# A change to a kernel

A Trainium2 kernel in Tile for eight cores. Each change is traced through the code before it is run; then its result is given, and at the end why.

## The inputs

From the reference program:

~~~python
D_MODEL = 1024
BATCH = 1
SEQ = 1024
DEPTH = 1
EPS = 1e-6
SSM_WIDTH = 512
SSM_GROUP = 16
SSM_GROUPS = SSM_WIDTH // SSM_GROUP
SSM_STATE = 64
DT_MIN = 1e-3
DT_MAX = 1e-1
NSA_HEADS = 8
NSA_KV_HEADS = 2
GQA_RATIO = NSA_HEADS // NSA_KV_HEADS
HEAD_DIM = 64
NSA_WIDTH = NSA_HEADS * HEAD_DIM
KV_WIDTH = NSA_KV_HEADS * HEAD_DIM
CMP_LEN = 32
CMP_STRIDE = 16
CMP_HIDDEN = 256
SLC_LEN = 64
N_SEL = 16
N_LOCAL = 2
WINDOW = 512
Q_BLOCK = 128
BIG = 1e4
REL_BUCKETS = 32
REL_MAX_DIST = 128
D_FF = -(-8 * D_MODEL // (3 * 256)) * 256
IN_SIZES = [SSM_WIDTH, NSA_WIDTH] + [KV_WIDTH] * 6 + [3 * NSA_HEADS, 2 * D_MODEL]
IN_COLS = sum(IN_SIZES)
IN_SPLITS = [int(v) for v in np.cumsum(IN_SIZES)[:-1]]
kernel_name = "hybrid_s5_nsa_gated_block"
~~~

The reference program's inputs, by name, type and shape, before any split over the cores:

~~~text
x: bfloat16 [1, 1024, 1024]
norm_mix_g: bfloat16 [1, 1024]
w_in: bfloat16 [1, 1024, 3864]
ssm_a_re: bfloat16 [1, 32, 64]
ssm_a_im: bfloat16 [1, 32, 64]
ssm_log_dt: bfloat16 [1, 32]
ssm_b_re: bfloat16 [1, 32, 64, 16]
ssm_b_im: bfloat16 [1, 32, 64, 16]
ssm_c_re: bfloat16 [1, 32, 16, 64]
ssm_c_im: bfloat16 [1, 32, 16, 64]
ssm_d: bfloat16 [1, 512]
ssm_w_glu: bfloat16 [1, 512, 512]
w_up_ssm: bfloat16 [1, 512, 1024]
cmp_pos_k: bfloat16 [1, 32, 64]
cmp_pos_v: bfloat16 [1, 32, 64]
cmp_w1_k: bfloat16 [1, 2048, 256]
cmp_w2_k: bfloat16 [1, 256, 64]
cmp_w1_v: bfloat16 [1, 2048, 256]
cmp_w2_v: bfloat16 [1, 256, 64]
rel_bias: bfloat16 [32, 8]
w_up_nsa: bfloat16 [1, 512, 1024]
w_out: bfloat16 [1, 1024, 1024]
norm_ffn_g: bfloat16 [1, 1024]
w_ffn_gate: bfloat16 [1, 1024, 2816]
w_ffn_up: bfloat16 [1, 1024, 2816]
w_ffn_down: bfloat16 [1, 2816, 1024]
norm_final_g: bfloat16 [1024]
~~~

## The kernel

This version passes the check below. Parts that the changes do not touch are left out, as marked.

~~~python
import math
import numpy as np
import ml_dtypes
import concourse.bass as bass
from concourse import mybir
BF = mybir.dt.bfloat16
F32 = mybir.dt.float32
AF = mybir.ActivationFunctionType
OP = mybir.AluOpType
AX = mybir.AxisListType
NEG = -1e30
TWO_PI = 2.0 * math.pi
MAGIC = 12582912.0
EPS = 1e-6
GROUPS = [list(range(8))]
SBUF_BYTES = 207 * 1024
S5_BYTES = 52 * 1024
def input_shard_spec():
    a = ("core_a", "core_b", "hbm")
    return {
        "x": (None, a, None),
        "ssm_a_re": (None, a, None),
# ... lines 23 to 33 left out
def _bucket(d):
    n = np.maximum(d, 0)
    nf = np.maximum(n, 1).astype(np.float32)
    large = 16 + (np.log(nf / np.float32(16)) / np.float32(math.log(128 / 16)) * np.float32(16)).astype(np.int32)
    large = np.minimum(large, 31)
    return np.where(n < 16, n, large)
def _onehot(d):
    oh = np.zeros((33, d.size), np.float32)
    b = _bucket(d)
    ok = d >= 0
    oh[b[ok], np.nonzero(ok)[0]] += 1.0
    oh[31, ok] -= 1.0
    oh[32, ~ok] = 1.0
    return oh
def _bf(a):
    return np.ascontiguousarray(a).astype(ml_dtypes.bfloat16)
def kernel(tc, ins, outs):
    nc = tc.nc
    V, S, P, T, D = nc.vector, nc.scalar, nc.gpsimd, nc.tensor, nc.sync
# ... lines 53 to 56 left out
    b_, c_ = ar // 16, ar % 16
# ... lines 58 to 79 left out
    with (
        tc.sbuf_pool(name="all", bufs=1) as kp,
        tc.tile_pool(name="dram", bufs=1, space=bass.MemoryType.DRAM) as dp,
        tc.psum_pool(name="psb", bufs=2) as pb,
        tc.psum_pool(name="pss", bufs=4) as pss,
    ):
        def big(nm):
            return pb.tile([128, 1024], F32, name=nm, tag="big")
        def sm(nm, dt=F32):
            return pss.tile([128, 512 if dt == F32 else 1024], dt, name=nm, tag="sm")
        plan = {"phase": 0.0, "s5": 0.0}
        arenas = {"main": (0, SBUF_BYTES - S5_BYTES, []), "s5": (SBUF_BYTES - S5_BYTES, SBUF_BYTES, [])}
        def room(shape, dt, arena="main"):
            lo_, hi_, tiles = arenas[arena]
            n = int(np.prod(shape[1:])) * (4 if dt == F32 else 2)
            n = (n + 31) // 32 * 32
            at = lo_
            for lo, hi in sorted((o, o + s_) for o, s_, e_ in tiles if e_ >= plan["s5" if arena == "s5" else "phase"]) + [(hi_, hi_)]:
                if lo - at >= n:
                    return at, n
                at = max(at, hi)
            return None, n
        def sb(shape, dt, nm, end=9, arena="main"):
            off, n = room(shape, dt, arena)
            assert off is not None, (nm, n, plan["phase"])
            arenas[arena][2].append((off, n, end))
            return kp.tile(shape, dt, name=nm, offset=off, tag="at_" + nm, bufs=1)
        def phase(p):
            plan["phase"] = p
        x = sb([128, 1024], BF, "x")
        kk = sb([128, 8, 3, 128], BF, "kk")
# ... lines 111 to 113 left out
        hg = sb([128, 8, 64], BF, "hg")
        z = sb([128, 8, 64], BF, "z")
        oall = sb([128, 8, 64], BF, "oall")
        with tc.collective(replica_groups=GROUPS, shared_outs=[t_[:] for t_ in (kk, vv, qq, uq, hg, z, oall)], sems=7) as cc:
            sems = list(cc.sems)
            def exchange(dst, src, **pattern):
                sem = sems.pop(0)
                inc = cc.remote_dma_broadcast_einops(dst, src, remote_sem=sem, **pattern)
                cc.wait_inc(sem, inc, acquire=[dst])
            def a2a(dst, src, pattern):
                exchange(dst, src, rearrange=pattern)
# ... lines 125 to 127 left out
            def bulk(out, in_, depth=2, after=None):
                d_ = D.dma_start(out=out, in_=in_)
                if after is not None:
                    tc.add_manual_dep(d_.ins, after.ins.name, mybir.DependencyInfo(mybir.DependencyClass.Sync, mybir.DependencyReason.DATA), reason="bulk start")
                if len(chain) >= depth:
                    tc.add_manual_dep(d_.ins, chain[-depth].ins.name, mybir.DependencyInfo(mybir.DependencyClass.Sync, mybir.DependencyReason.DATA), reason="bulk chain")
                chain.append(d_)
# ... lines 135 to 150 left out
            CC = sb([64, 256], BF, "CC", 3.9)
# ... lines 152 to 165 left out
            Bx = sb([128, 4, 16], BF, "Bx", 3.9)
            bre = ins["ssm_b_re"][0].rearrange("g p c -> p g c")
            bim = ins["ssm_b_im"][0].rearrange("g p c -> p g c")
            P.dma_start(out=Bs[0:64], in_=bre)
            P.dma_start(out=Bs[64:128], in_=bim)
# ... lines 171 to 173 left out
            V.memset(tab[:], NEG)
            P.dma_start(out=tab[0:32, :], in_=ins["rel_bias"][:, :])
            oht = sb([33, 752], BF, "oht", 0)
            D.dma_start(out=oht[:], in_=d_oh[:, :])
# ... lines 178 to 183 left out
            post = sb([32, 128], BF, "post", 3.9)
            D.dma_start(out=post[:, 0:64], in_=ins["cmp_pos_k"][0])
            D.dma_start(out=post[:, 64:128], in_=ins["cmp_pos_v"][0])
            dvec = sb([128, 4], BF, "dvec", 3.9)
            mhalf = sb([128, 1], F32, "mhalf")
            V.memset(mhalf[:], -0.5)
            warm = sb([128, 1], F32, "warm")
            S.activation(warm[:], mhalf[:], AF.Exp)
            hpi = sb([128, 1], F32, "hpi", 4, arena="s5")
            V.memset(hpi[:], 0.5 * math.pi)
            w2m = sb([128, 8, 192], BF, "w2m", 4)
            P.memset(w2m[:], 0.0)
            vct = sb([128, 2, 64], BF, "vct", 4)
            P.memset(vct[:], 0.0)
            kct = sb([128, 64], BF, "kct", 4)
            P.memset(kct[:], 0.0)
            hx = sb([128, 64], F32, "hx", 1)
            P.memset(hx[:], 0.0)
            fz = sb([128, 128], BF, "fz", 4)
            P.memset(fz[:], 0.0)
            P.memset(fz[32:33, :], NEG)
            Gc = sb([128, 4, 129], BF, "Gc", 4, arena="s5")
            Gs = sb([128, 4, 129], BF, "Gs", 4, arena="s5")
            P.memset(Gc[:, :, 0:1], 0.0)
            P.memset(Gs[:, :, 0:1], 0.0)
            def rstd_of(src, nm, junk):
                ss = sb([128, 1], F32, "ss_" + nm)
                S.activation(junk, src, AF.Square, accum_out=ss[:])
                ms = sb([128, 1], F32, "ms_" + nm)
                V.tensor_scalar(ms[:], ss[:], 1.0 / 1024, EPS, OP.mult, OP.add)
                r = sb([128, 1], F32, "r_" + nm)
                P.tensor_tensor(r[:], ms[:], mhalf[:], OP.pow)
                return r
            wselt = sb([64, 4, 240], BF, "wselt", 4)
            D.dma_start(out=wselt[:], in_=d_w[0:64, :].rearrange("p (g c) -> p g c", g=4))
            w1bd = sb([128, 32, 128], BF, "w1bd", 1)
            P.memset(w1bd[0:64, :, 64:128], 0.0)
            P.memset(w1bd[64:128, :, 0:64], 0.0)
            for t, nm in enumerate(["cmp_w1_k", "cmp_w1_v"]):
                D.dma_start(out=w1bd[64 * t:64 * t + 64, :, 64 * t:64 * t + 64], in_=ins[nm][0].rearrange("(l d) h -> d l h", d=64))
            w2r = sb([128, 4, 64], BF, "w2r", 1)
            for t, nm in enumerate(["cmp_w2_k", "cmp_w2_v"]):
                D.dma_start(out=w2r[64 * t:64 * t + 64], in_=ins[nm][0].rearrange("(r h) d -> h r d", h=64))
            for b in range(8):
                D.dma_start(out=dvec[16 * b:16 * b + 16, :], in_=ins["ssm_d"][0].rearrange("(g c) -> c g", g=4))
            gsel = sb([128, 2], F32, "gsel", 1)
            d_gs = nc.inline_tensor(np.concatenate([np.tile(np.array([[1.0, 0.0]], np.float32), (4 * 128, 1)),
                                                    np.tile(np.array([[0.0, 1.0]], np.float32), (4 * 128, 1))]), name="c_gsel")
            pid = D.partition_id()
            D.dma_start(out=gsel[:], in_=d_gs[bass.ds(pid * 128, 128), :])
            wgu, wdt = {}, {}
            wgr = ins["w_ffn_gate"][0].rearrange("(p k) n -> p k n", k=8)
            wur = ins["w_ffn_up"][0].rearrange("(p k) n -> p k n", k=8)
            wdr = ins["w_ffn_down"][0].rearrange("(m p) n -> p m n", p=128)
            def ffn_tile(shape, nm, end):
                for arena in ("main", "s5"):
                    if (arena == "main" or plan["phase"] > 4) and room(shape, BF, arena)[0] is not None:
                        return sb(shape, BF, nm, end, arena)
                return None
            def ffn_loads():
                for c in range(11):
                    if c not in wgu:
                        t_ = ffn_tile([128, 2, 8, 256], "wgu%d" % c, 6.005 + 0.01 * c)
                        if t_ is None:
                            return
                        wgu[c] = t_
                        bulk(t_[:, 0], wgr[:, :, 256 * c:256 * c + 256])
                        bulk(t_[:, 1], wur[:, :, 256 * c:256 * c + 256])
                for c in range(11):
                    if c not in wdt:
                        t_ = ffn_tile([128, 2, 1024], "wd%d" % c, 6.505 + 0.01 * c)
                        if t_ is None:
                            return
                        wdt[c] = t_
                        bulk(t_[:], wdr[:, 2 * c:2 * c + 2])
            def sf(shape, nm, dt=F32):
                return sb(shape, dt, nm, 4, arena="s5")
            s5v = {}
            def s5_setup():
                are, aim = lam[:, 0:4], lam[:, 4:8]
                sh3 = [128, 4, 16]
                def rnd(dst, src, E=V):
                    k_ = sf(list(dst.shape), "rk%d" % rnd.n)
                    rnd.n += 1
                    E.tensor_scalar(k_[:], src, MAGIC, None, OP.add)
                    E.tensor_scalar(k_[:], k_[:], MAGIC, None, OP.subtract)
                    E.tensor_tensor(dst, src, k_[:], OP.subtract)
# ... lines 271 to 285 left out
                tj = sf([128, 4, 128], "tj")
                P.tensor_tensor(tj[:], f8r[:].unsqueeze(2).to_broadcast([128, 4, 128]), jrow.unsqueeze(1).to_broadcast([128, 4, 128]), OP.mult)
                angj = sf([128, 2, 512], "angj")
                tjf = tj[:].rearrange("p g n -> p (g n)")
                rnd(angj[:, 0], tjf, E=P)
                mg = sf(sh3, "mg")
                V.tensor_tensor(mg[:], xx[:].unsqueeze(2).to_broadcast(sh3), ncst.unsqueeze(1).to_broadcast(sh3), OP.mult)
                S.activation(mg[:], mg[:], AF.Exp)
                tn = sf(sh3, "tn")
                V.tensor_tensor(tn[:], ft[:].unsqueeze(2).to_broadcast(sh3), ncst.unsqueeze(1).to_broadcast(sh3), OP.mult)
                ang = sf([128, 2, 64], "ang")
                rnd(ang[:, 0], tn[:].rearrange("p g n -> p (g n)"))
                yr = sf([128, 8], "yr")
                rnd(yr[:, 0:4], ft[:])
                V.tensor_scalar(yr[:, 4:8], yr[:, 0:4], 0.5, None, OP.mult)
                yield
                S.activation(ang[:, 1], ang[:, 0], AF.Abs)
                sn = sf([128, 2, 64], "sn")
                s1 = sf([128, 8], "s1")
                S.activation(sn[:, 0], ang[:, 0], AF.Sin, scale=TWO_PI)
                S.activation(sn[:, 1], ang[:, 1], AF.Sin, scale=-TWO_PI, bias=hpi[:])
                S.activation(s1[:], yr[:], AF.Sin, scale=TWO_PI)
                den = sf([128, 4], "den")
                t4 = sf([128, 4], "t4")
                V.tensor_tensor(den[:], are, are, OP.mult)
                V.tensor_tensor(t4[:], aim, aim, OP.mult)
                V.tensor_tensor(den[:], den[:], t4[:], OP.add)
                V.reciprocal(den[:], den[:])
                V.tensor_scalar(Bx[0:64].rearrange("p g c -> p (g c)"), Bx[0:64].rearrange("p g c -> p (g c)"), -1.0, None, OP.mult)
                yield
                R_ = sf(sh3, "R_", BF)
                I_ = sf(sh3, "I_", BF)
                V.tensor_tensor(R_[:], mg[:], sn[:, 1].rearrange("p (g n) -> p g n", g=4), OP.mult)
                V.tensor_tensor(I_[:], mg[:], sn[:, 0].rearrange("p (g n) -> p g n", g=4), OP.mult)
                yield
                cpl = [sf([128, 1024], "cpl%d" % b, BF) for b in range(2)]
                S.activation(angj[:, 1], angj[:, 0], AF.Abs)
                tjs = sf([128, 2, 512], "tjs")
                S.activation(tjs[:, 0], angj[:, 0], AF.Sin, scale=TWO_PI)
                S.activation(tjs[:, 1], angj[:, 1], AF.Sin, scale=-TWO_PI, bias=hpi[:])
                sinT, cosT = tjs[:, 0], tjs[:, 1]
                yield
                def cplx(nm, i0, n, a_, b_2, op):
                    o = sf([128, 4, n, 16], nm, BF)
                    sh = [128, 4, n, 16]
                    u1, u2 = (c_[:, 0:64 * n].rearrange("p (g n c) -> p g n c", g=4, n=n) for c_ in cpl)
                    V.tensor_tensor(u1, R_[:, :, i0:i0 + n].unsqueeze(3).to_broadcast(sh), a_[:].unsqueeze(2).to_broadcast(sh), OP.mult)
                    yield
                    V.tensor_tensor(u2, I_[:, :, i0:i0 + n].unsqueeze(3).to_broadcast(sh), b_2[:].unsqueeze(2).to_broadcast(sh), OP.mult)
                    yield
                    V.tensor_tensor(o[:], u1, u2, op)
                    yield
                    return o
                CB = yield from cplx("CB", 8, 8, Cb, Ca, OP.subtract)
                ex = mg[:, :, 8]
                em1 = sf([128, 4], "em1")
                cm1 = sf([128, 4], "cm1")
                nr = sf([128, 4], "nr")
                ni = sf([128, 4], "ni")
                qr = sf([128, 4], "qr")
                qi = sf([128, 4], "qi")
                t5 = sf([128, 4], "t5")
                V.scalar_tensor_tensor(em1[:], ex, 1.0, th[:], OP.add, OP.mult)
                V.scalar_tensor_tensor(cm1[:], s1[:, 4:8], -2.0, s1[:, 4:8], OP.mult, OP.mult)
                V.tensor_tensor(ni[:], ex, s1[:, 0:4], OP.mult)
                V.scalar_tensor_tensor(nr[:], cm1[:], 1.0, em1[:], OP.add, OP.mult)
                V.tensor_tensor(t4[:], ni[:], aim, OP.mult)
                V.tensor_tensor(nr[:], nr[:], cm1[:], OP.add)
                V.tensor_tensor(qi[:], ni[:], are, OP.mult)
                yield
                V.tensor_tensor(qr[:], nr[:], are, OP.mult)
                V.tensor_tensor(t5[:], nr[:], aim, OP.mult)
                V.tensor_tensor(qr[:], qr[:], t4[:], OP.add)
                V.tensor_tensor(qi[:], qi[:], t5[:], OP.subtract)
                V.tensor_tensor(qr[:], qr[:], den[:], OP.mult)
                V.tensor_tensor(qi[:], qi[:], den[:], OP.mult)
                yield
                qrb = qr[:].unsqueeze(2).to_broadcast(sh3)
                qib = qi[:].unsqueeze(2).to_broadcast(sh3)
                bs = sf(sh3, "bs", BF)
                bx = sf(sh3, "bx", BF)
                tb = [sf(sh3, "tb%d" % b) for b in range(4)]
                V.tensor_tensor(tb[0][:], Bs[:], qrb, OP.mult)
                V.tensor_tensor(tb[2][:], Bx[:], qrb, OP.mult)
                V.tensor_tensor(tb[1][:], Bx[:], qib, OP.mult)
                V.tensor_tensor(tb[3][:], Bs[:], qib, OP.mult)
                V.tensor_tensor(bs[:], tb[0][:], tb[1][:], OP.add)
                V.tensor_tensor(bx[:], tb[2][:], tb[3][:], OP.subtract)
                yield
                PB = yield from cplx("PB", 7, 8, bs, bx, OP.add)
                PBx = yield from cplx("PBx", 7, 8, bx, bs, OP.subtract)
                CA = yield from cplx("CA", 0, 16, Ca, Cb, OP.add)
                psp = sm("ps_pt", BF)
                PT = sf([128, 8, 128], "PT", BF)
                for g in range(4):
                    T.transpose(psp[:, 128 * g:128 * g + 128], PB[:, g].rearrange("p n c -> p (n c)"), ident)
                    T.transpose(psp[:, 512 + 128 * g:512 + 128 * g + 128], PBx[:, g].rearrange("p n c -> p (n c)"), ident)
                S.copy(PT[:].rearrange("p a b -> p (a b)"), psp[:])
                yield
                dv32 = sf([128, 4], "dv32")
                V.tensor_copy(dv32[:], dvec[:])
                yield
                dg = sf([128, 4, 128], "dg", BF)
                for g in range(4):
                    V.tensor_scalar(dg[:, g], ident, dv32[:, g:g + 1], None, OP.mult)
                psm = sm("ps_m")
                for g in range(4):
                    o = psm[:, 128 * g:128 * g + 128]
                    T.matmul(o, dg[:, g], adm, start=True, stop=False)
                    T.matmul(o, PB[:, g].rearrange("p n c -> p (n c)"), CA[:, g, 0:8].rearrange("p n c -> p (n c)"), start=False, stop=True)
                MT = sf([128, 4, 128], "MT", BF)
                V.tensor_tensor(MT[:], psm[:].rearrange("p (g m) -> p g m", g=4), mask.unsqueeze(1).to_broadcast([128, 4, 128]), OP.mult)
                yield
                rho = sf([128, 4, 128], "rho")
                S.copy(rho[:], mg[:, :, 15:16].to_broadcast([128, 4, 128]))
                V.memset(rho[:, :, 0:1], 0.0)
                yield
                s5v.update(PT=PT, MT=MT, rho=rho, CA=CA, CB=CB, cosT=cosT, sinT=sinT)
            def s5_run():
                PT, MT, rho, CA, CB, cosT, sinT = (s5v[n] for n in ("PT", "MT", "rho", "CA", "CB", "cosT", "sinT"))
                uqf = uq[:].rearrange("p r t -> p (r t)")
                uqs = uqf.rearrange("p (j s) -> p s j", s=8)
# ... lines 408 to 412 left out
                U = sf([128, 4, 128], "U", BF)
# ... lines 414 to 426 left out
                G = sf([128, 512], "G")
# ... lines 428 to 453 left out
            def s5_all():
                yield from s5_setup()
                yield from s5_run()
            fill = s5_all()
            def step(n):
                for _ in range(n):
                    if next(fill, "end") == "end":
                        return
            xn = sb([128, 1024], BF, "xn")
            xv = x[:].rearrange("t (p k) -> t k p", k=8)
            gmb = gmix[:].unsqueeze(2).to_broadcast([128, 8, 128])
            psx = sm("ps_xT", BF)
            psv = psx[:].rearrange("p (k t) -> p k t", k=8)
# ... lines 467 to 477 left out
            for hh in range(2):
                sl = slice(4 * hh, 4 * hh + 4)
                V.tensor_tensor(hlo[:, sl], prod[:, sl], hhi[:, sl], OP.subtract)
            ms1 = sb([128, 1], F32, "ms1")
            V.tensor_scalar(ms1[:], ss1[:], 1.0 / 1024, EPS, OP.mult, OP.add)
            r1 = sb([128, 1], F32, "r1")
            P.tensor_tensor(r1[:], ms1[:], mhalf[:], OP.pow)
# ... lines 485 to 488 left out
            T.transpose(psa[:, 64:128], CC[:, 0:128], ident[0:64, 0:64])
            T.transpose(psa[:, 128:192], CC[:, 128:256], ident[0:64, 0:64])
            lam = sb([128, 8], F32, "lam", 4, arena="s5")
            V.tensor_copy(lam[:], psa[:, 0:8])
            Ca = sb([128, 4, 16], BF, "Ca", 4, arena="s5")
            Cb = sb([128, 4, 16], BF, "Cb", 4, arena="s5")
            V.tensor_copy(Ca[:].rearrange("p g c -> p (g c)"), psa[:, 64:128])
            V.tensor_scalar(Ca[64:128].rearrange("p g c -> p (g c)"), psa[64:128, 64:128], -1.0, None, OP.mult)
            V.tensor_scalar(Cb[:].rearrange("p g c -> p (g c)"), psa[:, 128:192], -1.0, None, OP.mult)
            step(3)
            pkv1 = sm("ps_kv1")
            pkv2 = sm("ps_kv2")
            for k in range(8):
                T.matmul(pkv1[:, 0:512], hhi[:, k], wkv[:, k, 0:512], start=(k == 0), stop=False, skip_group_check=True)
                T.matmul(pkv2[:, 0:280], hhi[:, k], wkv[:, k, 512:792], start=(k == 0), stop=False, skip_group_check=True)
                T.matmul(pkv1[:, 256:384], hlo[:, k], wkv[:, k, 256:384], start=False, stop=(k == 7), skip_group_check=True)
                T.matmul(pkv2[:, 0:128], hlo[:, k], wkv[:, k, 512:640], start=False, stop=(k == 7), skip_group_check=True)
            psr = big("ps_tab")
            T.matmul(psr[0:1, 0:368], tab[:], oht[:, 0:368], start=True, stop=True)
            T.matmul(psr[0:1, 512:896], tab[:], oht[:, 368:752], start=True, stop=True)
            kx = [sb([128, 2, 128], BF, "kx%d" % t, 0) for t in range(3)]
            for t, pp, o_ in ((0, pkv1, 256), (1, pkv2, 0)):
                src = pp[:, o_:o_ + 128].rearrange("p (g c) -> p g c", g=2)
                V.tensor_scalar(kx[t][:, :, 0:64], src, r1[:], None, OP.mult)
                V.scalar_tensor_tensor(kx[t][:, :, 64:128], src, r1[:], kx[t][:, :, 0:64], OP.mult, OP.subtract)
            S.activation(kx[2][:].rearrange("p g (t c) -> p t g c", t=2), pkv1[:, 0:256].rearrange("p (t g c) -> p t g c", t=2, g=2), AF.Copy, scale=r1[:])
            rows = sb([1, 752], BF, "rows", 0)
            S.copy(rows[:, 0:368], psr[0:1, 0:368])
            S.copy(rows[:, 368:752], psr[0:1, 512:896])
            drow = dp.tile([1, 752], BF, name="drow")
# ... lines 519 to 524 left out
            def q_mm(ks):
                for k in ks:
                    for hl in range(2):
                        T.matmul(pq[:], (hhi, hlo)[hl][:, k], wq[:, k], start=(hl == 0 and k == 0), stop=(hl == 1 and k == 7))
# ... lines 529 to 540 left out
            for t, pp, o_ in ((0, pkv1, 384), (1, pkv2, 128)):
                src = pp[:, o_:o_ + 128].rearrange("p (g c) -> p g c", g=2).unsqueeze(2).to_broadcast([128, 2, 4, 64])
                dst = vsend[:, :, 64 * t:64 * t + 64].rearrange("p (g r) c -> p g r c", g=2)
                if t == 0:
                    V.tensor_scalar(dst, src, r1[:], None, OP.mult)
                else:
                    S.activation(dst, src, AF.Copy, scale=r1[:])
            V.tensor_scalar(vsend[:, :, 128:131], pkv2[:, 256:280].rearrange("p (s c) -> p s c", s=8), r1[:], None, OP.mult)
            a2a(vv[:], vsend[:], "R p S f -> S p R f")
# ... lines 550 to 552 left out
            V.tensor_scalar(qx[:, :, 0], pqv, r8[:], None, OP.mult)
            V.scalar_tensor_tensor(qx[:, :, 1], pqv, r8[:], qx[:, :, 0], OP.mult, OP.subtract)
            psq = sm("ps_qt", BF)
            for h in range(8):
# ... lines 557 to 563 left out
            for k in range(8):
                T.matmul(pu[:], hhi[:, k], wu_[:, k], start=(k == 0), stop=(k == 7))
            step(2)
            ux = sb([128, 512], BF, "ux", 0)
            V.tensor_scalar(ux[:], pu[:], r1[:], None, OP.mult)
            psut = sm("ps_ut", BF)
            for h in range(8):
                T.transpose(psut[0:64, 128 * h:128 * h + 128], ux[:, 64 * h:64 * h + 64], ident)
            usend = sb([64, 8, 128], BF, "usend", 0)
            psutv = psut[0:64, :].rearrange("p (s t) -> p s t", s=8)
            V.tensor_copy(usend[:, 0:4], psutv[:, 0:4])
            u_last = S.copy(usend[:, 4:8], psutv[:, 4:8])
            a2a(uq[:], usend[:], "R p S f -> S p R f")
            wbr = []
            for t in range(4):
                t_ = sb([128, 8, 512], BF, "wbr%d" % t, 4)
                for h in range(2):
                    bulk(t_[:, 4 * h:4 * h + 4], wr[:, 4 * h:4 * h + 4, 1816 + 512 * t:1816 + 512 * t + 512], after=u_last if t == 0 else None)
                wbr.append(t_)
            psp_ = sm("ps_pos", BF)
            T.transpose(psp_[:, 0:32], post[:], ident[0:32, 0:32])
            posT = sb([128, 32], BF, "posT", 1)
            V.tensor_copy(posT[:], psp_[:, 0:32])
            phase(1)
            psh = sm("ps_hb")
            for l in range(32):
                T.matmul(psh[:, 0:1], w1bd[:, l], posT[:, l:l + 1], start=(l == 0), stop=(l == 31))
            hb = sb([128, 1], F32, "hb", 1)
            V.tensor_copy(hb[:], psh[:, 0:1])
            psc = sm("ps_c")
            for l in range(32):
                T.matmul(psc[:, 64 * (l // 16):64 * (l // 16) + 64], w1bd[:, l], kk[:, :, 2, l % 16:128:16], start=(l % 16 == 0), stop=(l % 16 == 15))
            hx1 = sb([128, 64], F32, "hx1", 1)
            S.activation(hx1[:], psc[:, 0:64], AF.Identity, bias=hb[:])
            V.tensor_tensor(hx[:, 0:63], psc[:, 65:128], hx1[:, 0:63], OP.add)
            hy = sb([128, 64], F32, "hy", 1)
            V.tensor_tensor(hy[:], hx[:], hx[:], OP.mult)
            V.tensor_scalar(hy[:], hy[:], 0.044715, 1.0, OP.mult, OP.add)
            V.tensor_tensor(hy[:], hy[:], hx[:], OP.mult)
            S.activation(hy[:], hy[:], AF.Tanh, scale=math.sqrt(2.0 / math.pi))
            V.tensor_scalar(hx[:], hx[:], 0.5, None, OP.mult)
            hs = sb([128, 64], BF, "hs", 1)
            V.scalar_tensor_tensor(hs[:], hy[:], 1.0, hx[:], OP.add, OP.mult)
            exchange(hg[:], hs[:], repeat="R p f -> S p R f")
            for g in range(2):
                S.activation(w2m[0:64, 4 * g:4 * g + 4, 0:64], w2r[0:64], AF.Copy, scale=gsel[0:64, g:g + 1])
                S.activation(w2m[0:64, 4 * g:4 * g + 4, 64:128], w2r[0:64], AF.Copy, scale=gsel[0:64, g:g + 1])
                S.activation(w2m[64:128, 4 * g:4 * g + 4, 128:192], w2r[64:128], AF.Copy, scale=gsel[64:128, g:g + 1])
            phase(2)
            wglu = sb([128, 4, 512], BF, "wglu", 5)
            bulk(wglu[:], ins["ssm_w_glu"][0].rearrange("(k p) n -> p k n", p=128))
            wus = sb([128, 4, 1024], BF, "wus", 5)
            wun = sb([128, 4, 1024], BF, "wun", 5)
            wout = sb([128, 8, 1024], BF, "wout", 5)
            for t_, nm, n in ((wus, "w_up_ssm", 4), (wun, "w_up_nsa", 4), (wout, "w_out", 8)):
                v_ = ins[nm][0].rearrange("(k p) n -> p k n", p=128)
                for k in range(0, n, 2):
                    bulk(t_[:, k:k + 2], v_[:, k:k + 2])
            r05 = sb([128, 1], F32, "r05")
            V.tensor_scalar(r05[:], r1[:], 0.5, None, OP.mult)
            gT = sb([128, 4, 512], BF, "gT", 5)
            def branch_gate(qd):
                pg = sm("pg")
                for k in range(8):
                    T.matmul(pg[:], hhi[:, k], wbr[qd][:, k], start=(k == 0), stop=(k == 7))
                S.activation(gT[:, qd], pg[:], AF.Tanh, scale=r05[:])
            qsw = sb([128, 8, 128], BF, "qsw", 4)
            V.tensor_copy(qsw[0:64], qq[64:128])
            V.tensor_copy(qsw[64:128], qq[0:64])
            gat = sb([128, 8, 3], F32, "gat", 4)
            S.activation(gat[:, :, 2:3], vv[:, :, 128:129], AF.Tanh, scale=0.5)
            S.activation(gat[:, :, 0:2], vv[:, :, 129:131], AF.Tanh, scale=0.5)
            V.tensor_scalar(gat[:], gat[:], 0.5, 0.5, OP.mult, OP.add)
            osend = sb([128, 8, 64], BF, "osend", 4)
            sums = sb([128, 8, 3], F32, "sums", 4)
            mx = sb([128, 8, 3], F32, "mx", 4)
            obuf = sb([128, 8, 192], F32, "obuf", 4)
            eP = [sb([128, 1024], BF, "eP%d" % b, 4) for b in range(3)]
            pTs = [sb([128, 1024], BF, "pTs%d" % b, 4) for b in range(3)]
            eC = sb([128, 8, 64], BF, "eC", 4)
            pCT = sb([128, 4, 128], BF, "pCT", 4)
            st = {}
            def scores(ps, i, t, j0):
                for b0 in range(j0, i + 1, 4):
                    b1 = min(b0 + 4, i + 1)
                    o = ps[:, 128 * (b0 - j0):128 * (b1 - j0)]
                    mms = [(o, qq[:, i], kk[:, b0:b1, t]), (o, qsw[:, i], kk[:, b0:b1, t])]
                    for j in range(b0, b1):
                        oj = ps[:, 128 * (j - j0):128 * (j - j0) + 128]
                        if j == i - 1 and j + 1 < b1:
                            mms.append((ps[:, 128 * (j - j0):128 * (j - j0) + 256], jmat, hk[:, 0:256]))
                        elif j == i - 1:
                            mms.append((oj, jmat, hk[:, 0:128]))
                        elif j == i and j == b0:
                            mms.append((oj, jmat, hk[:, 128:256]))
                        if t == 1 and i - j == 4:
                            mms.append((oj, jmat, h4))
                    for e, (o_, a, b) in enumerate(mms):
                        T.matmul(o_, a, b, start=(e == 0), stop=(e == len(mms) - 1), skip_group_check=True)
            def stage1(u, i, t):
                j0 = 0 if t == 0 else max(0, i - 4)
                n = i + 1 - j0
                ps = big("pS")
                scores(ps, i, t, j0)
                V.tensor_reduce(mx[:, i, t:t + 1], ps[:, 0:128 * n], axis=AX.X, op=OP.max, negate=True)
                st[u] = (ps, j0, n)
            def exps(u, i, t):
                ps, j0, n = st[u]
                S.activation(eP[u % 3][:, 0:128 * n], ps[:, 0:128 * n], AF.Exp, bias=mx[:, i, t:t + 1], accum_out=sums[:, i, t:t + 1])
            def flip(u, i, t):
                ps, j0, n = st[u]
                pt = sm("pT", BF)
                for e in range(n):
                    T.transpose(pt[:, 128 * e:128 * e + 128], eP[u % 3][:, 128 * e:128 * e + 128], ident)
                (S.copy if t == 0 else V.tensor_copy)(pTs[u % 3][:, 0:128 * n], pt[:, 0:128 * n])
            def pv(u, i, t):
                ps, j0, n = st.pop(u)
                if t == 0:
                    st[i, "o"] = sm("pO")
                pO = st[i, "o"]
                for e in range(n):
                    T.matmul(pO[:, 64 * t:64 * t + 64], pTs[u % 3][:, 128 * e:128 * e + 128], vv[:, j0 + e, 64 * t:64 * t + 64], start=(e == 0), stop=(e == n - 1))
                if t == 1:
                    S.copy(obuf[:, i, 0:128], pO[:, 0:128])
            def combine(i0):
                sl = sums[:, i0:i0 + 4]
                V.tensor_scalar(sl, sl, 1e-30, None, OP.max)
                V.reciprocal(sl, sl)
                V.tensor_tensor(sl, sl, gat[:, i0:i0 + 4], OP.mult)
                ob = obuf[:, i0:i0 + 4].rearrange("p i (t c) -> p i t c", t=3)
                V.tensor_tensor(ob, ob, sl.unsqueeze(3).to_broadcast([128, 4, 3, 64]), OP.mult)
                V.tensor_tensor(ob[:, :, 0], ob[:, :, 0], ob[:, :, 1], OP.add)
                V.tensor_tensor(osend[:, i0:i0 + 4], ob[:, :, 0], ob[:, :, 2], OP.add)
            def cmp_branch():
                hgd = sb([128, 8, 2, 64], BF, "hgd", 4)
                V.tensor_copy(hgd[:], hg[:].unsqueeze(2).to_broadcast([128, 8, 2, 64]))
                psk2 = sm("ps_kc")
                for r in range(8):
                    T.matmul(psk2[:, 0:64], w2m[:, r, 0:128], hg[:, r], start=(r == 0), stop=(r == 7))
                for r in range(8):
                    T.matmul(psk2[:, 64:128], hgd[:, r].rearrange("p a n -> p (a n)"), w2m[:, r, 128:192], start=(r == 0), stop=(r == 7))
                kch = sb([128, 64], BF, "kch", 4)
                V.tensor_copy(kch[:, 0:63], psk2[:, 0:63])
                V.tensor_copy(kct[0:64, 0:63], kch[0:64, 0:63])
                V.tensor_tensor(kct[64:128, 0:63], psk2[64:128, 0:63], kch[64:128, 0:63], OP.subtract)
                V.tensor_copy(vct[0:64, 0], psk2[0:64, 64:128])
                V.tensor_copy(vct[64:128, 1], psk2[64:128, 64:128])
                yield
                pc = sm("pC")
                for i in range(8):
                    o = pc[:, 64 * i:64 * i + 64]
                    T.matmul(o, qq[:, i], kct[:], start=True, stop=False)
                    T.matmul(o, qsw[:, i], kct[:], start=False, stop=False)
                    T.matmul(o, fz[:], selc[:, 56 - 8 * i:120 - 8 * i], start=False, stop=True)
                V.tensor_reduce(mx[:, :, 2], pc[:].rearrange("p (i n) -> p i n", i=8), axis=AX.X, op=OP.max, negate=True)
                V.tensor_scalar(mx[:, :, 2], mx[:, :, 2], 1e20, None, OP.min)
                for i in range(8):
                    S.activation(eC[:, i], pc[:, 64 * i:64 * i + 64], AF.Exp, bias=mx[:, i, 2:3], accum_out=sums[:, i, 2:3])
                yield
                ptc = sm("pTc", BF)
                for i in range(4):
                    T.transpose(ptc[:, 128 * i:128 * i + 128], eC[:, 2 * i:2 * i + 2].rearrange("p a n -> p (a n)"), ident)
                V.tensor_copy(pCT[:].rearrange("p a n -> p (a n)"), ptc[:, 0:512])
                yield
                poc = sm("pOc")
                for i in range(8):
                    T.matmul(poc[:, 64 * i:64 * i + 64], pCT[:, i // 2], vct[:, i % 2], start=True, stop=True)
                S.copy(obuf[:, :, 128:192], poc[:].rearrange("p (i c) -> p i c", i=8))
                yield
            units = [(i, t) for i in range(7, -1, -1) for t in range(2)]
            cmpb = cmp_branch()
            nu = len(units)
            for u in range(nu + 2):
                if u < nu:
                    stage1(u, *units[u])
                if 0 <= u - 1 < nu:
                    flip(u - 1, *units[u - 1])
                if u < nu:
                    exps(u, *units[u])
                if u >= 2:
                    pv(u - 2, *units[u - 2])
                step(2 if u < 8 else 1)
                if u in (5, 7, 9, 11):
                    next(cmpb, None)
                if u in (11, 13, 15, 17):
                    branch_gate((u - 11) // 2)
                if u == 12:
                    combine(4)
            combine(0)
            step(1000)
            a2a(oall[:], osend[:], "R p S f -> S p R f")
            order.__exit__(None, None, None)
            ffn_loads()
        phase(5)
        def tok_t(src, nm):
            p_ = sm("pt_" + nm, BF)
            o = sb([128, 4, 128], BF, nm, 9)
            for k in range(4):
                T.transpose(p_[:, 128 * k:128 * k + 128], src[:, 128 * k:128 * k + 128], ident)
            V.tensor_copy(o[:].rearrange("p k t -> p (k t)"), p_[:, 0:512])
            return o
        zT = tok_t(z[:].rearrange("p r f -> p (r f)"), "zT")
        pgl = sm("pgl")
        for m in range(4):
            for k in range(4):
                T.matmul(pgl[:, 128 * m:128 * m + 128], wglu[:, k, 128 * m:128 * m + 128], zT[:, k], start=(k == 0), stop=(k == 3))
        gl = sb([128, 512], BF, "gl", 9)
        S.activation(gl[:], pgl[:], AF.Tanh, scale=0.5)
        z2 = sb([128, 4, 128], BF, "z2", 9)
        V.scalar_tensor_tensor(z2[:].rearrange("p k t -> p (k t)"), gl[:], 1.0, zT[:].rearrange("p k t -> p (k t)"), OP.add, OP.mult)
        oT = tok_t(oall[:].rearrange("p r f -> p (r f)"), "oT")
        ta = sb([128, 2, 512], F32, "ta", 9)
        tb_ = sb([128, 2, 512], F32, "tb_", 9)
        tt = sb([128, 2, 512], BF, "tt", 9)
        for n in range(2):
            pa = sm("pa")
            for k in range(4):
                T.matmul(pa[:], z2[:, k], wus[:, k, 512 * n:512 * n + 512], start=(k == 0), stop=(k == 3))
            V.scalar_tensor_tensor(ta[:, n], gT[:, n], 1.0, pa[:], OP.add, OP.mult)
        tT = sb([128, 8, 128], BF, "tT", 9)
        for n in range(2):
            pn = sm("pn")
            for k in range(4):
                T.matmul(pn[:], oT[:, k], wun[:, k, 512 * n:512 * n + 512], start=(k == 0), stop=(k == 3))
            V.scalar_tensor_tensor(tb_[:, n], gT[:, 2 + n], 1.0, pn[:], OP.add, OP.mult)
            V.scalar_tensor_tensor(tt[:, n], ta[:, n], 0.5, tb_[:, n], OP.mult, OP.add)
            ptt = sm("ptt", BF)
# ... lines 791 to 829 left out
                tg = sb([128, 256], F32, "tg%d" % c, plan["phase"])
                S.activation(tg[:], pf[:, 0:256], AF.Tanh, scale=0.5)
                t2 = sb([128, 256], F32, "t2%d" % c, plan["phase"])
# ... lines 833 to 855 left out
~~~

## The check

Each version is built for the chip and then run in the instruction-level simulator with its race detector on. The run must end, and the outputs must be finite and agree with the reference within bounds. A version can fail by a data race, a semaphore race, a deadlock, NaN or inf, wrong values, a read of memory that it has not written, or a refusal by the build. The simulator fills memory that was never written with NaN and refuses most reads of bytes that still belong to an earlier tile. Tile gives a tile its slot at its first write; tiles of one tag take their slots in the order in which the code first writes them, while other ready work may be reordered; a deadlock over slots is found when the kernel is built.

## Change 1, to the kernel above

~~~diff
--- before.py
+++ after.py
@@ -197,7 +197,7 @@
             P.memset(vct[:], 0.0)
             kct = sb([128, 64], BF, "kct", 4)
             P.memset(kct[:], 0.0)
-            hx = sb([128, 64], F32, "hx", 1)
+            hx = sb([128, 64], F32, "hx", 4)
             P.memset(hx[:], 0.0)
             fz = sb([128, 128], BF, "fz", 4)
             P.memset(fz[:], 0.0)
@@ -216,17 +216,17 @@
                 return r
             wselt = sb([64, 4, 240], BF, "wselt", 4)
             D.dma_start(out=wselt[:], in_=d_w[0:64, :].rearrange("p (g c) -> p g c", g=4))
-            w1bd = sb([128, 32, 128], BF, "w1bd", 1)
+            w1bd = sb([128, 32, 128], BF, "w1bd", 2)
             P.memset(w1bd[0:64, :, 64:128], 0.0)
             P.memset(w1bd[64:128, :, 0:64], 0.0)
             for t, nm in enumerate(["cmp_w1_k", "cmp_w1_v"]):
                 D.dma_start(out=w1bd[64 * t:64 * t + 64, :, 64 * t:64 * t + 64], in_=ins[nm][0].rearrange("(l d) h -> d l h", d=64))
-            w2r = sb([128, 4, 64], BF, "w2r", 1)
+            w2r = sb([128, 4, 64], BF, "w2r", 4)
             for t, nm in enumerate(["cmp_w2_k", "cmp_w2_v"]):
                 D.dma_start(out=w2r[64 * t:64 * t + 64], in_=ins[nm][0].rearrange("(r h) d -> h r d", h=64))
             for b in range(8):
                 D.dma_start(out=dvec[16 * b:16 * b + 16, :], in_=ins["ssm_d"][0].rearrange("(g c) -> c g", g=4))
-            gsel = sb([128, 2], F32, "gsel", 1)
+            gsel = sb([128, 2], F32, "gsel", 4)
             d_gs = nc.inline_tensor(np.concatenate([np.tile(np.array([[1.0, 0.0]], np.float32), (4 * 128, 1)),
                                                     np.tile(np.array([[0.0, 1.0]], np.float32), (4 * 128, 1))]), name="c_gsel")
             pid = D.partition_id()
@@ -318,25 +318,25 @@
                 V.tensor_tensor(R_[:], mg[:], sn[:, 1].rearrange("p (g n) -> p g n", g=4), OP.mult)
                 V.tensor_tensor(I_[:], mg[:], sn[:, 0].rearrange("p (g n) -> p g n", g=4), OP.mult)
                 yield
-                cpl = [sf([128, 1024], "cpl%d" % b, BF) for b in range(2)]
                 S.activation(angj[:, 1], angj[:, 0], AF.Abs)
                 tjs = sf([128, 2, 512], "tjs")
                 S.activation(tjs[:, 0], angj[:, 0], AF.Sin, scale=TWO_PI)
                 S.activation(tjs[:, 1], angj[:, 1], AF.Sin, scale=-TWO_PI, bias=hpi[:])
                 sinT, cosT = tjs[:, 0], tjs[:, 1]
                 yield
-                def cplx(nm, i0, n, a_, b_2, op):
+                cpl = {E: [sf([128, 1024 if E is P else 512], "cpl%d%d" % (n, b), BF) for b in range(2)] for n, E in enumerate((V, P))}
+                def cplx(nm, i0, n, a_, b_2, op, E):
                     o = sf([128, 4, n, 16], nm, BF)
                     sh = [128, 4, n, 16]
-                    u1, u2 = (c_[:, 0:64 * n].rearrange("p (g n c) -> p g n c", g=4, n=n) for c_ in cpl)
-                    V.tensor_tensor(u1, R_[:, :, i0:i0 + n].unsqueeze(3).to_broadcast(sh), a_[:].unsqueeze(2).to_broadcast(sh), OP.mult)
-                    yield
-                    V.tensor_tensor(u2, I_[:, :, i0:i0 + n].unsqueeze(3).to_broadcast(sh), b_2[:].unsqueeze(2).to_broadcast(sh), OP.mult)
-                    yield
-                    V.tensor_tensor(o[:], u1, u2, op)
-                    yield
+                    u1, u2 = (c_[:, 0:64 * n].rearrange("p (g n c) -> p g n c", g=4, n=n) for c_ in cpl[E])
+                    E.tensor_tensor(u1, R_[:, :, i0:i0 + n].unsqueeze(3).to_broadcast(sh), a_[:].unsqueeze(2).to_broadcast(sh), OP.mult)
+                    E.tensor_tensor(u2, I_[:, :, i0:i0 + n].unsqueeze(3).to_broadcast(sh), b_2[:].unsqueeze(2).to_broadcast(sh), OP.mult)
+                    E.tensor_tensor(o[:], u1, u2, op)
                     return o
-                CB = yield from cplx("CB", 8, 8, Cb, Ca, OP.subtract)
+                CB = cplx("CB", 8, 8, Cb, Ca, OP.subtract, P)
+                yield
+                CA = cplx("CA", 0, 16, Ca, Cb, OP.add, P)
+                yield
                 ex = mg[:, :, 8]
                 em1 = sf([128, 4], "em1")
                 cm1 = sf([128, 4], "cm1")
@@ -372,9 +372,9 @@
                 V.tensor_tensor(bs[:], tb[0][:], tb[1][:], OP.add)
                 V.tensor_tensor(bx[:], tb[2][:], tb[3][:], OP.subtract)
                 yield
-                PB = yield from cplx("PB", 7, 8, bs, bx, OP.add)
-                PBx = yield from cplx("PBx", 7, 8, bx, bs, OP.subtract)
-                CA = yield from cplx("CA", 0, 16, Ca, Cb, OP.add)
+                PBx = cplx("PBx", 7, 8, bx, bs, OP.subtract, P)
+                PB = cplx("PB", 7, 8, bs, bx, OP.add, V)
+                yield
                 psp = sm("ps_pt", BF)
                 PT = sf([128, 8, 128], "PT", BF)
                 for g in range(4):
@@ -495,7 +495,7 @@
             V.tensor_copy(Ca[:].rearrange("p g c -> p (g c)"), psa[:, 64:128])
             V.tensor_scalar(Ca[64:128].rearrange("p g c -> p (g c)"), psa[64:128, 64:128], -1.0, None, OP.mult)
             V.tensor_scalar(Cb[:].rearrange("p g c -> p (g c)"), psa[:, 128:192], -1.0, None, OP.mult)
-            step(3)
+            step(4)
             pkv1 = sm("ps_kv1")
             pkv2 = sm("ps_kv2")
             for k in range(8):
@@ -574,6 +574,7 @@
             V.tensor_copy(usend[:, 0:4], psutv[:, 0:4])
             u_last = S.copy(usend[:, 4:8], psutv[:, 4:8])
             a2a(uq[:], usend[:], "R p S f -> S p R f")
+            step(1)
             wbr = []
             for t in range(4):
                 t_ = sb([128, 8, 512], BF, "wbr%d" % t, 4)
@@ -582,43 +583,9 @@
                 wbr.append(t_)
             psp_ = sm("ps_pos", BF)
             T.transpose(psp_[:, 0:32], post[:], ident[0:32, 0:32])
-            posT = sb([128, 32], BF, "posT", 1)
+            posT = sb([128, 32], BF, "posT", 2)
             V.tensor_copy(posT[:], psp_[:, 0:32])
             phase(1)
-            psh = sm("ps_hb")
-            for l in range(32):
-                T.matmul(psh[:, 0:1], w1bd[:, l], posT[:, l:l + 1], start=(l == 0), stop=(l == 31))
-            hb = sb([128, 1], F32, "hb", 1)
-            V.tensor_copy(hb[:], psh[:, 0:1])
-            psc = sm("ps_c")
-            for l in range(32):
-                T.matmul(psc[:, 64 * (l // 16):64 * (l // 16) + 64], w1bd[:, l], kk[:, :, 2, l % 16:128:16], start=(l % 16 == 0), stop=(l % 16 == 15))
-            hx1 = sb([128, 64], F32, "hx1", 1)
-            S.activation(hx1[:], psc[:, 0:64], AF.Identity, bias=hb[:])
-            V.tensor_tensor(hx[:, 0:63], psc[:, 65:128], hx1[:, 0:63], OP.add)
-            hy = sb([128, 64], F32, "hy", 1)
-            V.tensor_tensor(hy[:], hx[:], hx[:], OP.mult)
-            V.tensor_scalar(hy[:], hy[:], 0.044715, 1.0, OP.mult, OP.add)
-            V.tensor_tensor(hy[:], hy[:], hx[:], OP.mult)
-            S.activation(hy[:], hy[:], AF.Tanh, scale=math.sqrt(2.0 / math.pi))
-            V.tensor_scalar(hx[:], hx[:], 0.5, None, OP.mult)
-            hs = sb([128, 64], BF, "hs", 1)
-            V.scalar_tensor_tensor(hs[:], hy[:], 1.0, hx[:], OP.add, OP.mult)
-            exchange(hg[:], hs[:], repeat="R p f -> S p R f")
-            for g in range(2):
-                S.activation(w2m[0:64, 4 * g:4 * g + 4, 0:64], w2r[0:64], AF.Copy, scale=gsel[0:64, g:g + 1])
-                S.activation(w2m[0:64, 4 * g:4 * g + 4, 64:128], w2r[0:64], AF.Copy, scale=gsel[0:64, g:g + 1])
-                S.activation(w2m[64:128, 4 * g:4 * g + 4, 128:192], w2r[64:128], AF.Copy, scale=gsel[64:128, g:g + 1])
-            phase(2)
-            wglu = sb([128, 4, 512], BF, "wglu", 5)
-            bulk(wglu[:], ins["ssm_w_glu"][0].rearrange("(k p) n -> p k n", p=128))
-            wus = sb([128, 4, 1024], BF, "wus", 5)
-            wun = sb([128, 4, 1024], BF, "wun", 5)
-            wout = sb([128, 8, 1024], BF, "wout", 5)
-            for t_, nm, n in ((wus, "w_up_ssm", 4), (wun, "w_up_nsa", 4), (wout, "w_out", 8)):
-                v_ = ins[nm][0].rearrange("(k p) n -> p k n", p=128)
-                for k in range(0, n, 2):
-                    bulk(t_[:, k:k + 2], v_[:, k:k + 2])
             r05 = sb([128, 1], F32, "r05")
             V.tensor_scalar(r05[:], r1[:], 0.5, None, OP.mult)
             gT = sb([128, 4, 512], BF, "gT", 5)
@@ -643,6 +610,16 @@
             eC = sb([128, 8, 64], BF, "eC", 4)
             pCT = sb([128, 4, 128], BF, "pCT", 4)
             st = {}
+            phase(2.5)
+            wglu = sb([128, 4, 512], BF, "wglu", 5)
+            bulk(wglu[:], ins["ssm_w_glu"][0].rearrange("(k p) n -> p k n", p=128))
+            wus = sb([128, 4, 1024], BF, "wus", 5)
+            wun = sb([128, 4, 1024], BF, "wun", 5)
+            wout = sb([128, 8, 1024], BF, "wout", 5)
+            for t_, nm, n in ((wus, "w_up_ssm", 4), (wun, "w_up_nsa", 4), (wout, "w_out", 8)):
+                v_ = ins[nm][0].rearrange("(k p) n -> p k n", p=128)
+                for k in range(0, n, 2):
+                    bulk(t_[:, k:k + 2], v_[:, k:k + 2])
             def scores(ps, i, t, j0):
                 for b0 in range(j0, i + 1, 4):
                     b1 = min(b0 + 4, i + 1)
@@ -694,7 +671,38 @@
                 V.tensor_tensor(ob, ob, sl.unsqueeze(3).to_broadcast([128, 4, 3, 64]), OP.mult)
                 V.tensor_tensor(ob[:, :, 0], ob[:, :, 0], ob[:, :, 1], OP.add)
                 V.tensor_tensor(osend[:, i0:i0 + 4], ob[:, :, 0], ob[:, :, 2], OP.add)
+            def compress():
+                psh = sm("ps_hb")
+                for l in range(32):
+                    T.matmul(psh[:, 0:1], w1bd[:, l], posT[:, l:l + 1], start=(l == 0), stop=(l == 31))
+                yield
+                hb = sb([128, 1], F32, "hb", 2)
+                V.tensor_copy(hb[:], psh[:, 0:1])
+                psc = sm("ps_c")
+                for l in range(32):
+                    T.matmul(psc[:, 64 * (l // 16):64 * (l // 16) + 64], w1bd[:, l], kk[:, :, 2, l % 16:128:16], start=(l % 16 == 0), stop=(l % 16 == 15))
+                yield
+                hx1 = sb([128, 64], F32, "hx1", 2)
+                S.activation(hx1[:], psc[:, 0:64], AF.Identity, bias=hb[:])
+                V.tensor_tensor(hx[:, 0:63], psc[:, 65:128], hx1[:, 0:63], OP.add)
+                hy = sb([128, 64], F32, "hy", 2)
+                V.tensor_tensor(hy[:], hx[:], hx[:], OP.mult)
+                V.tensor_scalar(hy[:], hy[:], 0.044715, 1.0, OP.mult, OP.add)
+                V.tensor_tensor(hy[:], hy[:], hx[:], OP.mult)
+                S.activation(hy[:], hy[:], AF.Tanh, scale=math.sqrt(2.0 / math.pi))
+                yield
+                V.tensor_scalar(hx[:], hx[:], 0.5, None, OP.mult)
+                hs = sb([128, 64], BF, "hs", 2)
+                V.scalar_tensor_tensor(hs[:], hy[:], 1.0, hx[:], OP.add, OP.mult)
+                exchange(hg[:], hs[:], repeat="R p f -> S p R f")
+                yield
+                for g in range(2):
+                    S.activation(w2m[0:64, 4 * g:4 * g + 4, 0:64], w2r[0:64], AF.Copy, scale=gsel[0:64, g:g + 1])
+                    S.activation(w2m[0:64, 4 * g:4 * g + 4, 64:128], w2r[0:64], AF.Copy, scale=gsel[0:64, g:g + 1])
+                    S.activation(w2m[64:128, 4 * g:4 * g + 4, 128:192], w2r[64:128], AF.Copy, scale=gsel[64:128, g:g + 1])
+                yield
             def cmp_branch():
+                yield from compress()
                 hgd = sb([128, 8, 2, 64], BF, "hgd", 4)
                 V.tensor_copy(hgd[:], hg[:].unsqueeze(2).to_broadcast([128, 8, 2, 64]))
                 psk2 = sm("ps_kc")
@@ -743,15 +751,17 @@
                 if u >= 2:
                     pv(u - 2, *units[u - 2])
                 step(2 if u < 8 else 1)
-                if u in (5, 7, 9, 11):
+                if u != 6:
                     next(cmpb, None)
-                if u in (11, 13, 15, 17):
-                    branch_gate((u - 11) // 2)
+                if u in (13, 15):
+                    branch_gate((u - 13) // 2)
                 if u == 12:
                     combine(4)
             combine(0)
             step(1000)
             a2a(oall[:], osend[:], "R p S f -> S p R f")
+            branch_gate(2)
+            branch_gate(3)
             order.__exit__(None, None, None)
             ffn_loads()
         phase(5)
~~~

### Trace

1. The diff, hunk by hunk.
   - `hx`, `w2r` and `gsel` go from end 1 to 4. `w1bd` goes to 2.
   - `cpl` becomes two pairs, keyed by engine: V gets 512 columns, P gets 1024. `cplx` loses its yields and takes an engine. CB, CA and PBx run on P, PB on V.
   - `step(3)` becomes `step(4)`, and a `step(1)` follows the `uq` exchange.
   - `posT` gets end 2. The compression block and `phase(2)` leave their old place.
   - `phase(2.5)` and the four weight loads come after `pCT`.
   - `compress()` is a generator at the head of `cmp_branch`. Its `hb`, `hx1`, `hy` and `hs` have end 2.
   - `cmpb` advances on every trip but u = 6. Gates 0 and 1 run at u = 13 and 15, gates 2 and 3 after the last exchange.

2. Are the P operands legal? CB, CA and PBx read `R_`, `I_`, `Ca`, `Cb`, `bs`, `bx` and write `cpl` and `o`, all SBUF bf16. The Trainium skill's PSUM page bars GpSimd only from PSUM, and none of these is PSUM. For CA, `64 * n` = 1024 fits P's pair. For PB on V, 64 * 8 = 512 fits V's pair. P's three calls share scratch, but each access goes through tracked tiles, so Tile orders them.

3. Are the inputs written first? R_ and I_ are written one segment before `tjs`, and CB follows the `tjs` yield. `Ca` and `Cb` are written before `step(4)`. `bs` and `bx` precede PBx. The names CB, CA, PB and PBx stay ordinary returned tiles, and `s5v.update` still finds CA and CB. The lines 271 to 285 are left out, so the exact segment count is open. At least fourteen yields remain in setup. The printed steps before the `uq` exchange are 4 and 2, and steps in unseen lines are not guessed at.

4. s5 space: `cpl` goes from 2 * 2048 = 4096 to 2 * 1024 + 2 * 2048 = 6144 bytes. The total includes tiles of the left-out lines of `s5_run`, so it cannot be formed.

5. The generator by trip. u = 0: `psh`. u = 1: `hb`, `psc`. u = 2: `hx1`, `hx`, `hy`. u = 3: `hs` and the `hg` exchange. u = 4: `w2m`. u = 5: `hgd`, `kct`, `vct`. u = 6: nothing. u = 7: `pc`. u = 8: `pCT`. u = 9: `obuf[:, :, 128:192]`. u = 10 ends it. At u = 12 `combine(4)` reads rows 4 to 7. Their last `pv` is unit 7 at u = 9, and the compressed part is from u = 9 too. Values arrive in time.

6. Semaphores: `sems.pop(0)` hands each exchange its own semaphore of seven. Moving `hg` may change which index it takes, but the same program runs on every core and none is shared. The wait moves with the exchange.

7. PSUM slots of tag `sm`, four deep. `psh` lives from u = 0 to the `hb` copy at u = 1, with `pT` and any s5 tiles between. `psc` lives to u = 2, beside `pT` and `pO`. Does a fifth tile wait on a release written later? It may, but the releasing reads of `psh` and `psc` come at u = 1 and u = 2. No cycle is shown here. The late gates read `wbr` and `hhi`, and write `gT`, whose end is 5.

8. Arena at `phase(2.5)`. `room` keeps as occupied only tiles with `e_ >= plan[...]`. `w1bd` and `posT` have end 2, so `wglu`, `wus`, `wun` and `wout` may take their bytes, while compress reads them afterwards at u = 0 and 1. Is that a stale read? A later tile over the same bytes has to wait for the older one's release, which covers all its accessors, including the later matmuls. So the DMA is delayed. Nothing printed in u = 0 or 1 needs those four weights, so this one is a wait, not a cycle.

9. The tiles made inside compress. At that moment `plan["phase"]` is 2.5, and `hb = sb([128, 1], F32, "hb", 2)` appends end 2. The next `room` filters on `e_ >= 2.5`, so `hb` is invisible at once. In the passing code the phase was 1 and the end 1, so 1 >= 1 kept each one occupied. Now every one of the four is placed as if the others did not exist.

10. Run first fit with sizes 32, 256, 256 and 128.
    - `hx1` and `hy` have the same size and no allocation that counts between them, so they get the same offset. The last read of `hx1` is `V.tensor_tensor(hx[:, 0:63], psc[:, 65:128], hx1[:, 0:63], OP.add)`, before `hy` is first written. That order is harmless.
    - `hb` takes the lowest gap of at least 32. `hx1` takes the lowest of at least 256. If it is the same gap, they share the offset, and `S.activation(hx1[:], psc[:, 0:64], AF.Identity, bias=hb[:])` first writes `hx1` while it reads `hb`.
    - `hs` takes the lowest gap of at least 128, `hy` the lowest of at least 256. If it is the same gap, `V.scalar_tensor_tensor(hs[:], hy[:], 1.0, hx[:], OP.add, OP.mult)` first writes `hs` over `hy` while it reads `hy`.

11. What follows from an overlap? The new tile gets its bytes when the old one is released. The old tile's release needs all its accessors done, and one of them is the very instruction that is the new tile's first write. The instruction waits for itself, and no reordering helps. The build finds such a slot cycle.

12. Can a sliver separate them? A gap of 128 to 224 bytes below the first gap of 256 would hold `hs` apart from `hy`, and any lower gap of 32 to 224 would keep `hb` from `hx1`. The small tiles `r05`, `gat`, `sums` and `mx` (32, 96, 96, 96) could leave such remnants. The allocations in lines 111 to 113, 135 to 150 and 152 to 165 are left out, so the gap list cannot be drawn. Both separations are needed for the change to escape.

13. Weighing. Engine legality, data order, semaphores and PSUM tiles show no fault. The lifetimes do: end 2 under phase 2.5 leaves four live tiles unprotected, two pairs of which meet in one instruction. Unless leftover gaps happen to split both pairs, the build should report a deadlock over slots. Wrong data from the overlap is the lesser alternative. The forecast is a deadlock, with real doubt left by the unseen layout.

Verdict before the run: it deadlocks (chance of passing: 38 in 100).

### Result

The version deadlocked.

~~~text
concourse.bass_interp.DeadlockException: Deadlock detected!
Tile gfin_1267 (needed by I-1268, InstDMACopy from kernel.py::813) is waiting for a slot of tag 'at_gfin' of pool 'all' (bufs=1); live tiles on the bytes of that tag's free slots: pTs1_480, pTs2_481.
Tile hs_723 (needed by I-724, InstTensorScalarPtr from kernel.py::696) is waiting for a slot of tag 'at_hs' of pool 'all' (bufs=1); live tiles on the bytes of that tag's free slots: hy_673.
Tile wgu0_1290 (needed by I-1291, InstDMACopy from kernel.py::129) is waiting for a slot of tag 'at_wgu0' of pool 'all' (bufs=1); live tiles on the bytes of that tag's free slots: wglu_484.
If tiles on the same bytes must be live at the same time, give one of them other bytes, for example with offset= or a larger ring window.
Core 0, ins I-725, InstRemoteDMABroadcastHostgenTriggerAnt from kernel.py::121 deadlocked waiting for instruction I-724, InstTensorScalarPtr from kernel.py::696 to complete in instruction I-725
Core 0, ins I-726, InstRemoteWaitInc from kernel.py::122 deadlocked waiting for instruction I-725, InstRemoteDMABroadcastHostgenTriggerAnt from kernel.py::121 to complete in instruction I-726
Core 0, ins I-733, InstTensorReduce from kernel.py::645 deadlocked waiting for instruction I-724, InstTensorScalarPtr from kernel.py::696 to start in instruction I-733
Core 0, ins I-740, InstTensorCopy from kernel.py::655 deadlocked waiting for instruction I-733, InstTensorReduce from kernel.py::645 to start in instruction I-740
Core 0, ins I-741, InstActivation from kernel.py::649 deadlocked waiting for instruction I-733, InstTensorReduce from kernel.py::645 to complete in instruction I-741
Core 0, ins I-784, InstTensorCopy from kernel.py::414 deadlocked waiting for instruction I-741, InstActivation from kernel.py::649 to start in instruction I-784
Core 0, ins I-787, InstMatmult from kernel.py::419 deadlocked waiting for instruction I-784, InstTensorCopy from kernel.py::414 to complete in instruction I-787
[cut]
~~~

## Trying a fix

Steps 9 to 11 found it: `hs_723` waits for bytes that `hy_673` holds, and I-724, the first write of `hs`, reads `hy`. The four tiles of `compress` need an end of at least 2.5; 4 matches `hgd`. The message is cut.

~~~diff
--- before.py
+++ after.py
@@ -677,5 +677,5 @@
                     T.matmul(psh[:, 0:1], w1bd[:, l], posT[:, l:l + 1], start=(l == 0), stop=(l == 31))
                 yield
-                hb = sb([128, 1], F32, "hb", 2)
+                hb = sb([128, 1], F32, "hb", 4)
                 V.tensor_copy(hb[:], psh[:, 0:1])
                 psc = sm("ps_c")
@@ -683,8 +683,8 @@
                     T.matmul(psc[:, 64 * (l // 16):64 * (l // 16) + 64], w1bd[:, l], kk[:, :, 2, l % 16:128:16], start=(l % 16 == 0), stop=(l % 16 == 15))
                 yield
-                hx1 = sb([128, 64], F32, "hx1", 2)
+                hx1 = sb([128, 64], F32, "hx1", 4)
                 S.activation(hx1[:], psc[:, 0:64], AF.Identity, bias=hb[:])
                 V.tensor_tensor(hx[:, 0:63], psc[:, 65:128], hx1[:, 0:63], OP.add)
-                hy = sb([128, 64], F32, "hy", 2)
+                hy = sb([128, 64], F32, "hy", 4)
                 V.tensor_tensor(hy[:], hx[:], hx[:], OP.mult)
                 V.tensor_scalar(hy[:], hy[:], 0.044715, 1.0, OP.mult, OP.add)
@@ -693,5 +693,5 @@
                 yield
                 V.tensor_scalar(hx[:], hx[:], 0.5, None, OP.mult)
-                hs = sb([128, 64], BF, "hs", 2)
+                hs = sb([128, 64], BF, "hs", 4)
                 V.scalar_tensor_tensor(hs[:], hy[:], 1.0, hx[:], OP.add, OP.mult)
                 exchange(hg[:], hs[:], repeat="R p f -> S p R f")
~~~

With end 4 each of the four tiles counts as occupied at phase 2.5, so `hs` cannot take the bytes of `hy`, nor `hx1` those of `hb`. They hold 32 + 256 + 256 + 128 = 672 bytes, and `hgd` with 2048 must still find a gap; the printed sizes likely leave room. Later exchanges and the late gates have not yet been seen to run, so a hidden second fault remains possible. A pass is the likelier result. Chance of passing: 83 in 100.

The patched version passed the check.

The run confirms that end 4 removes the slot cycle and that the later exchanges and gates complete; it was not run on a chip. The patch cures the fault and keeps the move of `compress()`. It gives up reuse of 672 bytes during phase 2.5, including the harmless sharing of `hx1` and `hy`. The try's sentence that all four tiles need an end of at least 2.5 says too much. The end of `hy` alone decides the reported overlap, because `hs` is placed after it and reads it in its own first write. The end of `hb` guards the pair that did not stop the run. No printed tile placed after `hx1` or `hs` reads it in its own first write. The four lines were tested only together. The forecast's room estimate rested partly on left-out lines. No other printed place needs mending.

## Why change 1 failed

The rule that decides is in the code: `room` keeps a tile's bytes only while `e_ >= plan["s5" if arena == "s5" else "phase"]` holds. Before the change the four tiles were allocated after `phase(1)` with end 1, and 1 >= 1 kept each one's bytes from the next. That overlapping tiles wait for the earlier one's last use comes from the tool's slot rule, which the message bears out.

On a chip. The build stops while the instructions are being ordered, so no program exists and nothing reaches a chip.

The trace in hindsight. The forecast was right. Steps 9 to 11 decided it. Step 12 holds in "Both separations are needed for the change to escape": one overlap alone was enough to fail. Step 13's other pair, `hb` and `hx1`, is not among the waiting or holding tiles, so it did not stop the run. Step 12's doubt about leftover gaps is settled for the pair that failed: none separated it. Steps 3, 4 and 12 rested on left-out lines. None of step 8's four weights is named as waiting; `wglu_484` appears only as a live holder, so it had its slot. The patched version passed with `w1bd` and `posT` still at end 2, which agrees with step 8's reading of a wait and no cycle.

To carry over. When allocations move under a later phase of a hand-kept lifetime plan, compare each tile's end with the phase in force where it is now allocated; an end below it lets the next tile land on a live one, and an instruction that reads the old and first writes the new cannot start.
